# A change to a kernel

A Trainium2 kernel in raw Bass. Each change is traced through the code before it is run; then its result is given, and at the end why.

## The inputs

From the reference program:

~~~python
D_MODEL = 1024
BATCH = 1
SEQ = 512
DEPTH = 1
HEAD_DIM = 64
A_Q_HEADS = 8
A_KV_HEADS = 2
A_WINDOW = 128
B_GROUPS = ((128, 1), (512, 4), (2048, 16))
B_HEADS_PER_GROUP = 8
A_WIDTH = A_Q_HEADS * HEAD_DIM
B_WIDTH = B_HEADS_PER_GROUP * HEAD_DIM
N_BRANCHES = 2
N_BUCKETS = 32
MAX_DISTANCE = 1024
REL_HEADS = A_Q_HEADS + len(B_GROUPS) * B_HEADS_PER_GROUP
PROJ_SIZES = (A_WIDTH, A_KV_HEADS * HEAD_DIM, A_KV_HEADS * HEAD_DIM,
              len(B_GROUPS) * B_WIDTH, len(B_GROUPS) * B_WIDTH, len(B_GROUPS) * B_WIDTH,
              A_WIDTH, B_WIDTH, N_BRANCHES * D_MODEL)
IN_WIDTH = sum(PROJ_SIZES)
EPS = 1e-6
NEG_INF = -1e30
DEPTH_2 = 2
D_MIX = D_MODEL
A_HEADS = 4
A_WIDTH_2 = A_HEADS * HEAD_DIM
A_CHUNK = 128
B_HEADS = 8
B_DK = 64
B_DV = 64
B_WIDTH_2 = B_HEADS * B_DV
B_CONV = 4
B_CHUNK = 64
C_HEADS = 4
C_DK = 32
C_DV = 64
C_KEY = C_HEADS * C_DK
C_WIDTH = C_HEADS * C_DV
C_RANK = 16
C_TAU = 16.0
C_CHUNK = 64
D_FF = 2816
EPS_2 = 1e-5
def setup_inputs(seed=0):
    out = dict(first_inputs(seed))
    for name, value in second_inputs(seed + 1).items():
        if name != "x":
            out[name + "_2"] = value
    return out
def setup_inputs(seed=0):
    import zlib
    import numpy as np
    out = dict(_drawn_inputs(seed))
    spreads = {}
    factors = {'norm_gain': 8.0,
     'q_norm_a': 8.0,
     'k_norm_a': 8.0,
     'q_norm_b': 8.0,
     'k_norm_b': 8.0,
     'sink_a': 8.0,
     'b_merge': 8.0,
     'sgu_ln_g_2': 8.0,
     'sgu_ln_b_2': 58.326,
     'sgu_b_2': 3.52,
     'gdn_norm_g_2': 2.719,
     'gla_gate_up_2': 3.661,
     'gla_gate_b_2': 8.0,
     'gla_norm_g_2': 5.053}
    for name, (base, spread) in spreads.items():
        noise = np.random.default_rng([zlib.crc32(name.encode()), seed]).standard_normal(out[name].shape)
        drawn = base * np.exp(spread * noise) if base else spread * noise
        out[name] = jnp.asarray(drawn.astype(out[name].dtype))
    for name, factor in factors.items():
        out[name] = (out[name] * factor).astype(out[name].dtype)
    return out
~~~

## The kernel

This version passes the check below. Parts that the changes do not touch are left out, as marked.

~~~python
from contextlib import ExitStack
from itertools import chain
import numpy as np
import concourse.bass as bass
from concourse import mybir
F32 = mybir.dt.float32
F32R = mybir.dt.float32r
ALU = mybir.AluOpType
ACT = mybir.ActivationFunctionType
AXX = mybir.AxisListType.X
P = 128
TOK = 512
# ... lines 13 to 66 left out
def normed_by(n):
    return 1 + max(m for m, j in enumerate(QK) if tile_kind(j) in (("q", n), ("k", n - n % 2 if n < 4 else n)))
def v_tile(n):
    return max(j for j in range(2 * PROJ) if tile_kind(j) == ("v", 0 if n < 4 else n - n % 2))
def slots():
    steps = [(6, 7), (8, 9), (10, 11)] + [(12 + 3 * i, 13 + 3 * i, 14 + 3 * i) for i in range(13)]
    share, last = {}, {0: -5, 1: -5, 2: -4, 3: -3, 4: -2, 5: -1}
    for n, tiles in enumerate(steps):
# ... lines 75 to 86 left out
SHARE, LAST = slots()
# ... lines 88 to 101 left out
def bias_constants():
    out = np.zeros((P, 2048), np.float32)
    r = np.arange(512)
    for t, (stride, mid) in enumerate(((1, 255), (4, 127))):
        out[buckets((r - mid) * stride), 512 * t + r] = 1
    for g, (mid, step) in enumerate(((255, 1), (255, 1), (127, 1), (127, 4))):
# ... lines 108 to 111 left out
def const_columns():
# ... lines 113 to 127 left out
    put("head_rows", (r[:, None] // 64 == np.arange(32)[None, :] % 2) / 64.0)
# ... lines 129 to 153 left out
SIGNALS = {
# ... lines 155 to 160 left out
    "bias_consts_in": "constants of the bias rows",
# ... lines 162 to 203 left out
    "head_ms": "mean squares of a group of tiles, by token",
    "head_std": "root",
    "head_rstd": "reciprocal",
    "head_spread": "a tile's reciprocals over its features",
# ... lines 208 to 218 left out
    "spatial_pool": "GpSimd: masked w, gain, bias",
    "spatial_pe": "mixed tokens of two heads",
    "spatial_std": "root of the variance",
    "spatial_dve": "VectorE: statistics, norm, bias",
# ... lines 223 to 238 left out
    "columns_negated": "negated columns (ahead of every use by the bias rows' signals)",
    "bias_ps": "bias rows in PSUM",
    "bias_row": "bias rows in SBUF",
    "bias_dram": "bias rows in DRAM",
# ... lines 243 to 254 left out
    "att_logits": "with bias, and their minimum (they are negated)",
# ... lines 256 to 299 left out
def program(nc, stream, pk, sg, consts, bias_consts, rel, p1, x_in, out):
    with ExitStack() as ctx:
# ... lines 302 to 333 left out
        tmp = sb("tmp", 168, [P, 6, TOK])
# ... lines 335 to 366 left out
        ps = nc.alloc_psum_tensor("ps", [P, 8, TOK], F32)
# ... lines 368 to 408 left out
        def C(name):
            a, w = CONST_AT[name]
            return const[:, a:a + w]
        sel = C("sel").rearrange("p (a b) -> p a b", a=PAIRS)
        seln = C("seln").rearrange("p (a b) -> p a b", a=2)
        head_mean2 = C("head_mean").rearrange("p (b i) -> p b i", b=2)[:, :, 0]
        def bc(v, n=NCH):
            return v.unsqueeze(1).to_broadcast([P, n, v.shape[1]])
        def col(v):
            return v.unsqueeze(2).to_broadcast([P, v.shape[1], CH])
        def chunks(v):
            return v.rearrange("p (c t) -> p c t", t=CH)
        landed = [sem("landed0"), sem("landed1")]
        evac = [sem("evac0"), sem("evac1")]
        s = {name: sem(name) for name in SIGNALS}
        block = ctx.enter_context(nc.Block())
        BASE_E = (BASE - MERGE0) // 2
        E0_PER = (OFF_DN1 + OFF_DN2 - OFF_IN) // 2
        N_CHUNKS = BASE + LAYERS * PER + 2
        def n_evac(l, p, off):
            n = (min(off, OFF_DN1) + (max(off - OFF_IN, 0) if off <= OFF_DN2 else OFF_DN2 - OFF_IN)) // 2
            if p:
                n += max(min(off, OFF_IN) - OFF_DN1, 0) // 2 + max(off - OFF_DN2, 0) // 2
            return l * (E0_PER + p * 2 * KT) + BASE_E + n
        def c_no(l, off):
            return l * PER + BASE + off
        def z_no(l, w):
            return l * 26 + (0, 9, 17)[w]
        def sq_no(l, w):
            return l * 17 + (0, 6, 11)[w]
        def eps_col(name):
            k = ("eps_ln", "eps2", "eps_l2").index(name)
            return cols[:, k:k + 1]
        IN_CQK, IN_AU, IN_ROWS, IN_CV, IN_AV, IN_CR, IN_QKV, IN_Z = 0, 1, 2, 3, 4, 5, 6, 12
        GROUPS, NORMED, FIRST = 4, 14, (0, 4, 8, 10)
        ROW_SLOTS = (4, 5, 2, 3)
        def norm_columns(l, pe, g, tiles, bank, src):
            for t in range(tiles):
                pe.wait_ge(s["head_square"], l * NORMED + FIRST[g] + t + 1)
                for m in range(4):
                    c = 16 * g + 8 * t + 2 * m
                    mm = nc.tensor.matmul(ps[:, bank, c:c + 2], tmp[:, src + t, m * P:(m + 1) * P], head_mean2, start=True, stop=True)
            mm.then_inc(s["head_ms"], 1)
        def norm_spread(l, pe, g, t, bank):
            pe.wait_ge(s["head_rstd"], l * GROUPS + g + 1)
            for m in range(4):
                for b in range(2):
# ... lines 456 to 465 stand in the diff
        def row_roots(l, act, g):
            act.wait_ge(s["head_ms"], l * GROUPS + g + 1)
            nc.scalar.activation(tmp[:, 0, :], ps[:, 5, :], ACT.Sqrt, scale=64.0, bias=eps_col("eps_l2")).then_inc(s["head_std"], 1)
        def row_reciprocals(l, dve, g):
            dve.wait_ge(s["head_std"], l * GROUPS + g + 1)
            nc.vector.reciprocal(tmp[:, 0, :], tmp[:, 0, :]).then_inc(s["head_rstd"], 1)
        def norm_squares(l, act, g, tiles, dst):
            if g:
                act.wait_ge(s["head_ms"], l * GROUPS + g)
            for t, tile in enumerate(tiles):
                nc.scalar.activation(tmp[:, dst + t, :], tile, ACT.Square).then_inc(s["head_square"], 1)
        def norm_roots(l, act, g, tiles, bank, scale, eps):
            c = slice(16 * g, 16 * g + 8 * tiles)
            act.wait_ge(s["head_ms"], l * GROUPS + g + 1)
            nc.scalar.activation(ncol[:, 0, c], ps[:, bank, c], ACT.Sqrt, scale=scale, bias=eps).then_inc(s["head_std"], 1)
        def norm_reciprocals(l, dve, g, tiles):
            c = slice(16 * g, 16 * g + 8 * tiles)
            dve.wait_ge(s["head_std"], l * GROUPS + g + 1)
            nc.vector.reciprocal(ncol[:, 1, c], ncol[:, 0, c]).then_inc(s["head_rstd"], 1)
        def norm_apply(l, dve, g, t, tile, factor, bank):
            dve.wait_ge(s["head_spread"], l * NORMED + FIRST[g] + t + 1)
            nc.vector.scalar_tensor_tensor(out=tile, in0=tile, scalar=factor, in1=ps[:, bank, :], op0=ALU.mult, op1=ALU.mult).then_inc(s["head_normed"], 1)
        def qk_tile(t):
            return qkv[:, t, :]
        def gla_at(c, h):
            a = 256 * (h // 2) + c // 2 * CH
            return ps[64 * (h % 2):64 * (h % 2) + 64, 6 + c % 2, a:a + CH]
        def between(l, pe, j, q):
            te = nc.tensor
            g = j - 8
            at = (j, q)
            if at == (IN_CV, 4):
                pe.wait_ge(evac[0], n_evac(l, 0, OFF_IN) + IN_ROWS // 2 + 1)
                te.matmul(ps[:, 4, :], params[64:80, PK_UP:PK_UP + P], rows[64:80, :], start=True, stop=True).then_inc(s["gla_logits"], 1)
            if at == (6, 2):
                pe.wait_ge(s["gate_dve"], l * 4 + 4)
                pe.wait_ge(s["gate_act"], l * 5 + 5)
                pe.sem_inc(s["apart_pe"], 1)
                for base_, bank in ((32, 4), (0, 5)):
                    for c in range(NCH):
                        for b in range(2):
                            mm = te.matmul(ps[64 * b:64 * b + 64, bank, c * PAIRS:(c + 1) * PAIRS], decay_sum[base_:base_ + 8, c * CH:(c + 1) * CH],
                                           seln[base_:base_ + 8, b, :], start=True, stop=True)
                mm.then_inc(s["columns_ps"], 1)
            if at in ((7, 2), (7, 3)):
                pe.wait_ge(*((s["gla_dve"], l * 16 + 6) if q == 2 else (s["gla_half"], l * 2 + 1)))
                for c in range(NCH):
                    for h in (0, 1) if q == 2 else (2, 3):
                        a = 256 * (h // 2) + c // 2 * CH
                        mm = te.matmul(ps[64 * (c % 2):64 * (c % 2) + 64, 6 + h % 2, a:a + CH], tmp[32 * h:32 * h + 32, 1, c * CH:(c + 1) * CH],
# ... lines 516 to 521 left out
            if at == (9, 1):
                norm_rows(l, pe, 0)
            if at == (11, 1):
                pe.wait_ge(s["head_normed"], l * NORMED + 4)
                norm_rows(l, pe, 1)
            if at == (8, 2):
                pe.wait_ge(s["gla_dve"], l * 16 + 7)
                pe.sem_inc(s["apart_pe"], 1)
                for t in range(4):
                    mm = te.transpose(ps[:, 5, t * P:(t + 1) * P], cqk[:, 1, t * P:(t + 1) * P], C("ident"))
# ... lines 532 to 552 left out
            if at == (11, 3):
                pe.wait_ge(s["head_std"], l * GROUPS + 2)
                norm_columns(l, pe, 2, 2, 5, 4)
            if at in ((9, 4), (10, 1)):
                pe.wait_ge(*((s["head_rstd"], l * GROUPS + 1) if q == 4 else (s["head_normed"], l * NORMED + 2)))
                pe.sem_inc(s["apart_pe"], 1)
                for a, bank in ((0, 4), (1, 5)) if q == 4 else ((2, 4), (3, 5)):
                    row_spread(l, pe, 0, a, bank)
            if at == (11, 4):
                pe.wait_ge(s["head_rstd"], l * GROUPS + 2)
                pe.wait_ge(s["head_std"], l * GROUPS + 3)
                pe.wait_ge(s["gla_out"], l * 4 + 4)
                pe.sem_inc(s["apart_pe"], 1)
                for a in range(4):
                    row_spread(l, pe, 1, a, 4 + a)
# ... lines 568 to 578 left out
            if at == (IN_Z, 1):
                pe.wait_ge(s["head_normed"], l * NORMED + 8)
                for t in range(2):
                    norm_spread(l, pe, 2, t, 6 + t)
# ... lines 583 to 592 left out
        def in_products_act(l, act, round_chunk):
            ac = nc.scalar
            into = {IN_AU: (au, ACT.Gelu_apprx_tanh), IN_AV: (av, ACT.Gelu_apprx_tanh), IN_CR: (cr, ACT.Silu)}
            for j in range(IN_Z):
# ... lines 597 to 614 left out
                if j == IN_CR:
                    act.wait_ge(s["gla_dve"], l * 16 + 3)
                    ac.activation(tmp[:, 0, :], bcum[:, :], ACT.Exp, scale=1 / 16).then_inc(s["gla_gate_act"], 1)
                    ac.activation(tmp[:, 1, :], bcum[:, :], ACT.Exp, scale=-1 / 16).then_inc(s["gla_gate_act"], 1)
                    ac.activation(gtA[:, :], chunks(bcum[:, :])[:, :, 63], ACT.Exp, scale=1 / 16).then_inc(s["gla_gate_act"], 1)
                    act.wait_ge(s["gla_dve"], l * 16 + 4)
                    ac.activation(tmp[:, 2, :], tmp[:, 2, :], ACT.Exp, scale=1 / 16).then_inc(s["gla_gate_act"], 1)
                    act.wait_ge(s["spatial_dve"], l * 16 + 8)
                    ac.activation(sgt[:, :], mv[:, :, 1], ACT.Sqrt, bias=eps_col("eps2")).then_inc(s["spatial_std"], 1)
# ... lines 624 to 640 left out
                if c == 4:
                    act.wait_ge(s["gla_out"], l * 4 + 4)
                    norm_squares(l, act, 2, [oA[:, 0, :], oA[:, 1, :]], 4)
                    norm_roots(l, act, 2, 2, 5, 1.0, eps_col("eps2"))
        def gates_act(l, act):
            ac = nc.scalar
            act.wait_ge(s["gla_logits"], l + 1)
            ac.activation(la[:, :], ps[:, 4, :], ACT.Abs, bias=params[:, PK_GB:PK_GB + 1]).then_inc(s["gla_gate_act"], 1)
            act.wait_ge(evac[0], n_evac(l, 0, OFF_IN) + IN_ROWS // 2 + 1)
            ac.activation(tmp[32:40, 3, :], rows[32:40, :], ACT.Abs, bias=params[32:40, PK_DT:PK_DT + 1]).then_inc(s["gate_act"], 1)
# ... lines 651 to 653 left out
            ac.activation(tmp[32:40, 3, :], tmp[32:40, 3, :], ACT.Exp, scale=-1.0).then_inc(s["gate_act"], 1)
            ac.activation(exp_a[32:40, 0:1], params[32:40, PK_ALOG:PK_ALOG + 1], ACT.Exp).then_inc(s["gate_act"], 1)
            act.wait_ge(s["gla_gate_act"], l * 7 + 2)
            ac.activation(la[:, :], la[:, :], ACT.Ln, bias=1.0).then_inc(s["gla_gate_act"], 1)
            act.wait_ge(s["gate_act"], l * 5 + 2)
            ac.activation(tmp[32:40, 3, :], tmp[32:40, 3, :], ACT.Ln, bias=1.0).then_inc(s["gate_act"], 1)
            ac.activation(decay_sum[0:8, :], rows[0:8, :], ACT.Sigmoid).then_inc(s["gate_act"], 1)
        def in_products_dve(l, dve, rest_chunk):
            ve = nc.vector
            a0 = l * 16
            for j in range(IN_Z):
# ... lines 665 to 712 left out
                if c in (2, 4):
                    row_reciprocals(l, dve, c // 2 - 1)
                if c == 1:
                    dve.wait_ge(s["gla_pe"], l * 4 + 1)
                    up4 = C("upper64").unsqueeze(1).to_broadcast([P, 4, CH])
# ... lines 718 to 726 left out
                if c == 4:
                    norm_reciprocals(l, dve, 2, 2)
            for t in range(2):
                norm_apply(l, dve, 2, t, oA[:, t, :], params[:, PK_LAN:PK_LAN + 1], 6 + t)
        def gates_dve(l, dve):
# ... lines 732 to 738 left out
            ve.tensor_tensor_scan(bcum[:, :], C("keep"), la[:, :], 0.0, ALU.mult, ALU.add).then_inc(s["gla_dve"], 1)
            dve.wait_ge(s["gla_dve"], a0 + 3)
            ve.tensor_tensor(chunks(tmp[:, 2, :]), chunks(bcum[:, :])[:, :, 63].unsqueeze(2).to_broadcast([P, NCH, CH]), chunks(bcum[:, :]),
# ... lines 742 to 745 left out
            ve.tensor_tensor(rows[32:40, :], rows[32:40, :], tmp[32:40, 3, :], ALU.add).then_inc(s["gate_dve"], 1)
# ... lines 747 to 749 left out
            ve.tensor_tensor_scan(decay_sum[32:40, :], C("keep")[32:40, :], rows[32:40, :], 0.0, ALU.mult, ALU.add).then_inc(s["gate_dve"], 1)
        def decayed_qk(l, dve):
# ... lines 752 to 754 left out
            ve.scalar_tensor_tensor(out=cqk[:, 0, :], in0=cqk[:, 0, :], scalar=32.0 ** -0.5, in1=tmp[:, 0, :], op0=ALU.mult, op1=ALU.mult).then_inc(s["gla_dve"], 1)
            ve.tensor_tensor(tmp[:, 1, :], tmp[:, 1, :], cqk[:, 1, :], ALU.mult).then_inc(s["gla_dve"], 1)
            dve.wait_ge(s["gla_gate_act"], l * 7 + 7)
            dve.wait_ge(s["gla_dve"], a0 + 6)
            ve.tensor_tensor(cqk[:, 1, :], cqk[:, 1, :], tmp[:, 2, :], ALU.mult).then_inc(s["gla_dve"], 1)
# ... lines 760 to 801 left out
        def mixer_pe(l, pe, chunk_q, out_early):
            te = nc.tensor
            d0 = l * PAIR_DVE * PAIRS
            def pair(pr):
# ... lines 806 to 817 left out
                else:
                    pe.wait_ge(s["head_normed"], l * NORMED + 10)
                    pe.wait_ge(s["head_std"], l * GROUPS + 3)
# ... lines 821 to 828 left out
            def turned(pr):
                pe.wait_ge(s["pair_dve"], d0 + pr * PAIR_DVE + 8)
                pe.sem_inc(s["apart_pe"], 1)
                for c in range(NCH):
                    for b in (0, 64):
                        mm = te.matmul(ps[b:b + 64, TURNED[pr], c * CH:(c + 1) * CH], tmp[b:b + 64, 4 + pr % 2, c * CH:(c + 1) * CH],
                                       C("eye64")[b:b + 64, :], start=True, stop=True)
                mm.then_inc(s["pair_turned"], 1)
            def by_token(src, pr, bank):
                for c in range(NCH):
                    for b in (0, 64):
                        mm = te.matmul(ps[b:b + 64, bank, c * CH:(c + 1) * CH], src[b:b + 64, pr, c * CH:(c + 1) * CH],
                                       C("eye64")[b:b + 64, :], start=True, stop=True)
# ... lines 842 to 882 left out
            def level(lev, last, first=False):
                for pr in range(PAIRS):
# ... lines 885 to 889 left out
                    for c in range(NCH):
                        for b in (0, 64):
                            mm = te.matmul(ps[b:b + 64, pr, c * CH:(c + 1) * CH], tmp[b:b + 64, pr, c * CH:(c + 1) * CH],
                                           Tm[b:b + 64, pr, c, :], start=True, stop=True)
                    mm.then_inc(s["level_x"], 1)
                for pr in range(PAIRS):
# ... lines 896 to 902 left out
                    for a, (lt, rt) in enumerate(((TT, Xb), (Xb, TT))):
# ... lines 904 to 951 left out
        def mixer_act(l, act, round_chunk):
# ... lines 953 to 955 left out
            def pair(pr):
                late = pr > 0
                act.wait_ge(s["pair_dve"], d0 + pr * PAIR_DVE - late + 2)
                ac.activation(tmp[:, 1, :], ps[:, 5, :], ACT.Exp).then_inc(s["pair_act"], 1)
                act.wait_ge(s["pair_dve"], d0 + pr * PAIR_DVE - late + 3)
                ac.activation(tmp[:, 2, :], tmp[:, 2, :], ACT.Exp).then_inc(s["pair_act"], 1)
            def gate(j):
                p = j % 2
                act.wait_ge(s["chunk_used"], n + j + 1)
                ac.activation(zs[:, 2 * p:2 * p + 2, :], ps[:, 2 * p:2 * p + 2, :], ACT.Silu).then_inc(evac[p], 1)
            def by_token(dst, pr, m, bank):
                act.wait_ge(s["by_token_ps"], l * 8 + m + 1)
                ac.activation(dst[:, pr], chunks(ps[:, bank, :]), ACT.Copy).then_inc(s["by_token_sb"], 1)
            pair(0)
            gate(IN_Z)
            round_chunk(n + IN_Z + 2, 0)
            pair(1)
            pair(2)
            by_token(vN, 0, 0, V_BANK[0])
            gate(IN_Z + 1)
            pair(3)
            mix_hi(l, act, ((0, au[:, 0, :], "spatial_done", 1), (1, au[:, 1, :], "spatial_done", 2), (6, cr[:, 0, :], "gla_done", 1), (7, cr[:, 1, :], "gla_done", 2)))
            for pr in range(1, PAIRS):
                by_token(vN, pr, pr, V_BANK[pr])
            for pr in range(PAIRS):
                act.wait_ge(s["mixed_lo"], l * 8 + pr + 1)
                by_token(kN, pr, 4 + pr, K_BANK[pr])
            act.wait_ge(s["pair_dve"], d0 + PAIR_DVE * PAIRS)
            ac.activation(gtot[:, :, :], glast[:, :, :], ACT.Exp).then_inc(s["factor_act"], 1)
            ac.activation(egN[:, :, :], gN[:, :, :], ACT.Exp).then_inc(s["factor_act"], 1)
            act.wait_ge(s["factor_dve"], l * 2 + 1)
            ac.activation(kdN[:, :, :], kdN[:, :, :], ACT.Exp).then_inc(s["factor_act"], 1)
            def level(lev):
                for pr in range(PAIRS):
                    act.wait_ge(s["level_x"], l * 20 + lev * 4 + pr + 5)
                    act.wait_ge(s["level_tx"], l * 20 + lev * 4 + pr + 1)
                    ac.activation(Xb[:, pr, :, :], chunks(ps[:, pr, :]), ACT.Copy).then_inc(s["level_x_sb"], 1)
            level(0)
            round_chunk(n + IN_Z + 3, 1)
            with act.Fori(1, 5) as lev:
                level(lev)
            for pr in range(PAIRS):
                act.wait_ge(s["wu_ps"], l * 8 + pr + 1)
                ac.activation(nwT[:, pr, :, :], chunks(ps[:, pr, :]), ACT.Copy, scale=-1.0).then_inc(s["w_sb"], 1)
            for c in range(NCH):
                act.wait_ge(s["rec_out"], l * 8 + c + 1)
                ac.activation(oT[:, :, c * CH:(c + 1) * CH], ps[:, 1 + c % 2, 0:256].rearrange("p (a t) -> p a t", t=CH), ACT.Copy).then_inc(s["rec_out_sb"], 1)
# ... lines 1003 to 1009 stand in the diff
            for k, src, name, n in tiles:
                act.wait_ge(s[name], l * {"spatial_done": 2, "delta_done": 4, "gla_done": 2}[name] + n)
                nc.scalar.activation(xh[:, k, :], src, ACT.Copy).then_inc(s["mixed_hi"], 1)
        def mix_rest(l, pool, tiles, n0):
            for m, (k, src) in enumerate(tiles):
                pool.wait_ge(s["mixed_hi"], l * 8 + n0 + m + 1)
                nc.gpsimd.tensor_tensor(xl[:, k, :], src, xh[:, k, :].bitcast(F32), ALU.subtract).then_inc(s["mixed_lo"], 1)
        def mixer_pool(l, pool):
            gp = nc.gpsimd
            for j in range(IN_Z):
                if j >= 2:
                    rest(pool, c_no(l, OFF_IN) + j + 2, j % 2)
                if j == 2:
                    pool.wait_ge(s["spatial_params_in"], l * 16 + 16)
                    gp.tensor_tensor(sgw, sgw, C("upper128").unsqueeze(1).to_broadcast([P, 4, P]), ALU.mult).then_inc(s["spatial_pool"], 1)
                if j == 6:
                    pool.wait_ge(s["spatial_dve"], l * 16 + 13)
                    gp.tensor_tensor(av[:, :, :], av[:, :, :], sgp[:, SG_G:SG_G + 256].unsqueeze(1).to_broadcast([P, 4, 256]), ALU.mult).then_inc(s["spatial_pool"], 1)
                    pool.wait_ge(s["spatial_pool"], l * 3 + 2)
                    gp.tensor_tensor(av[:, :, :], av[:, :, :], sgp[:, SG_B:SG_B + 256].unsqueeze(1).to_broadcast([P, 4, 256]), ALU.add).then_inc(s["spatial_pool"], 1)
            for pr in range(PAIRS):
                d0 = l * PAIR_DVE * PAIRS + pr * PAIR_DVE
                if pr == 3:
                    mix_rest(l, pool, ((0, au[:, 0, :]), (1, au[:, 1, :]), (6, cr[:, 0, :]), (7, cr[:, 1, :])), 0)
                if pr < 3:
                    pool.wait_ge(s["pair_dve"], d0 + 5)
                    gp.tensor_tensor(pT[:, pr], pT[:, pr], bc(C("upper64")), ALU.mult).then_inc(s["pair_pool"], 1)
                pool.wait_ge(s["pair_dve"], d0 + 8)
                gp.tensor_tensor(TT[:, pr], bc(C("eye64")), chunks(tmp[:, 4 + pr % 2, :]), ALU.subtract).then_inc(s["pair_pool"], 1)
                if pr == 3:
                    gp.tensor_tensor(pT[:, pr], pT[:, pr], bc(C("upper64")), ALU.mult).then_inc(s["pair_pool"], 1)
            a0 = CONST_AT["upT2"][0]
            def masks(lev):
                for pr in range(PAIRS):
                    pool.wait_ge(s["level_x"], l * 20 + lev * 4 + pr + 1)
                    pool.sem_inc(s["apart_pool"], 1)
                    gp.tensor_tensor(chunks(tmp[:, pr, :]), LT[:, pr], bc(const[:, lev * 64 + a0:lev * 64 + a0 + 64]), ALU.mult).then_inc(s["level_l"], 1)
            def by_token(v, pr):
                return v[:, :, pr].unsqueeze(2).to_broadcast([P, NCH, CH])
            for lev in range(PAIRS):
                if lev:
                    masks(lev)
                else:
                    pool.wait_ge(s["by_token_sb"], l * 8 + 8)
                    pool.wait_ge(s["factor_dve"], l * 2 + 2)
# ... lines 1055 to 1063 left out
        def mixer_dve(l, dve):
            ve = nc.vector
            d0 = l * PAIR_DVE * PAIRS
            def first_t(pr):
                dve.wait_ge(s["pair_turned"], l * 4 + pr + 1)
                ve.tensor_tensor(Tm[:, pr], bc(C("eye64")), chunks(ps[:, TURNED[pr], :]), ALU.subtract).then_inc(s["pair_dve"], 1)
            for pr in range(PAIRS):
# ... lines 1071 to 1077 left out
                ve.tensor_tensor(chunks(tmp[:, 0, :]), R, col(gN[:, :, pr]), ALU.subtract).then_inc(s["pair_dve"], 1)
# ... lines 1079 to 1082 left out
                ve.tensor_scalar(tmp[:, 2, :], tmp[:, 0, :], 0.0, None, ALU.min).then_inc(s["pair_dve"], 1)
# ... lines 1084 to 1086 left out
                ve.tensor_tensor(qT[:, pr, :], qT[:, pr, :], tmp[:, 1, :], ALU.mult).then_inc(s["pair_dve"], 1)
                dve.wait_ge(s["pair_act"], a1 + 2)
                ve.tensor_tensor(pT[:, pr], qk, chunks(tmp[:, 2, :]), ALU.mult).then_inc(s["pair_dve"], 1)
                ve.tensor_tensor(chunks(tmp[:, 3, :]), chunks(tmp[:, 2, :]), bR, ALU.mult).then_inc(s["pair_dve"], 1)
                done(6 + late)
                ve.tensor_tensor(LT[:, pr], chunks(tmp[:, 3, :]), kk, ALU.mult).then_inc(s["pair_dve"], 1)
                done(7 + late)
                if pr >= 2:
                    dve.wait_ge(s["pair_pool"], (l * PAIRS + pr) * 2 - 2)
                ve.tensor_tensor(chunks(tmp[:, 4 + pr % 2, :]), LT[:, pr], bc(C("upT1")), ALU.mult).then_inc(s["pair_dve"], 1)
                if pr == 0:
                    dve.wait_ge(s["head_normed"], l * NORMED + 10)
                    for a in range(2):
                        ve.tensor_tensor(cr[:, a, :], cr[:, a, :], oA[:, a, :], ALU.mult).then_inc(s["gla_done"], 1)
            first = CONST_AT["upT2"][0]
            def mask(pr):
                dve.wait_ge(s["level_x"], l * 20 + pr + 1)
                ve.tensor_tensor(chunks(tmp[:, pr, :]), LT[:, pr], bc(const[:, first:first + 64]), ALU.mult).then_inc(s["level_l"], 1)
            mask(0)
            mask(1)
            first_t(PAIRS - 1)
            ve.memset(state[:, 0], 0.0).then_inc(s["rec_state"], 1)
            k0 = l * 2
            ve.tensor_tensor(kdN[:, :, :], glast[:, :, :], gN[:, :, :], ALU.subtract).then_inc(s["factor_dve"], 1)
            mask(2)
            mask(3)
            dve.wait_ge(s["factor_act"], l * 3 + 2)
            ve.tensor_tensor(bgN[:, :, :], bN[:, :, :], egN[:, :, :], ALU.mult).then_inc(s["factor_dve"], 1)
            def level(lev, last):
                for pr in range(PAIRS):
                    dve.wait_ge(s["level_tx"], l * 20 + lev * 4 + pr + 5)
                    for a, M in enumerate((Tm, TT)):
                        if a or not last:
                            ve.tensor_tensor(M[:, pr], M[:, pr], chunks(ps[:, 4 + 2 * (pr % 2) + a, :]), ALU.subtract).then_inc(s["level_t"], 1)
            with dve.Fori(0, 4) as lev:
                level(lev, False)
            level(4, True)
            for pr in range(PAIRS):
                dve.wait_ge(s["wu_ps"], l * 8 + 4 + pr + 1)
                ve.tensor_copy(u_own[:, pr, :, :], chunks(ps[:, 4 + pr, :])).then_inc(s["u_sb"], 1)
            dve.wait_ge(s["u_sb"], l * 4 + 4)
            for c in range(NCH):
                dve.wait_ge(s["rec_u"], l * 8 + c + 1)
                if c:
                    dve.wait_ge(s["rec_out"], l * 8 + c)
                ve.tensor_tensor(unew[:, :, :], u_own[:, :, c, :], ps[:, 0, 0:256].rearrange("p (a t) -> p a t", t=CH), ALU.add).then_inc(s["rec_unew"], 1)
                dve.wait_ge(s["rec_state"], l * 9 + c + 1)
                if c:
                    dve.wait_ge(s["rec_decayed"], l * 8 + c)
                ve.tensor_tensor(tmp[:, 0, 0:256].rearrange("p (a t) -> p a t", t=CH), state[:, c % 2], gtot[:, c, :].unsqueeze(2).to_broadcast([P, PAIRS, CH]),
                                 ALU.mult).then_inc(s["rec_decayed"], 1)
                dve.wait_ge(s["rec_decayed"], l * 8 + c + 1)
# ... lines 1139 to 1145 stand in the diff
                ve.tensor_tensor(oT[:, pr, :], oT[:, pr, :], zs[:, pr, :], ALU.mult).then_inc(s["delta_done"], 1)
        def view(v, r):
            return v.rearrange("p (l r) -> p r l", r=r)
        def own(v, r):
            return v.rearrange("p (r l) -> p r l", r=r)
        def tiled(v, r):
            return view(v, r) if r == 4 else v.rearrange("p (a l) -> p a l", l=P)
        def back(v):
            return v.rearrange("p (a l) -> p a l", l=P)[:, :, ::-1]
        def gate_tile(i):
            return zg[:, i, :] if i < 6 else zg_far[:, i - 6, :]
        def unit(u):
            n, h, i = u // 8, 2 * (u // 8 % 4) + u % 2, u % 8 // 2
            return n, ORDER[n // 4], h, i
        def key_tiles(g, i):
            return [j for j in (i - 1, i, i + 1) if 0 <= j < 4] if WIDE[g] else [i]
        def norm_bank(m):
            return 2 + m % 2 if m < 2 else 2
        def probs_bank(v):
            return (6, 3)[v % 2]
        def bias_of(g, h, i):
            if not WIDE[g]:
                return (bias_near, bias_far)[g == 3][:, h, :]
            a = P if i == 0 else 0
            return bias_wide[:, h, a:a + P * len(key_tiles(g, i))]
        def rest(pool, n, p):
            pool.wait_ge(s["chunk_hi"], n + 1)
            pool.wait_ge(s["chunk_lo"], n)
            nc.gpsimd.tensor_tensor(wl[:, p, :], raw[:, p, :], wh[:, p, :].bitcast(F32), ALU.subtract).then_inc(s["chunk_lo"], 1)
        def block1_pool(pool):
            gp = nc.gpsimd
            pool.dma_start(rel_table[0:32, :], rel).then_inc(s["rel_in"], 16)
            pool.dma_start(params1[:, :], p1).then_inc(s["first_params_in"], 16)
            for k in H_POOL:
                pool.wait_ge(s["h_tile_hi"], k + 1)
                gp.tensor_tensor(xl[:, k, :], h_new[:, k % 4, :], xh[:, k, :].bitcast(F32), ALU.subtract).then_inc(s["h_tile_lo"], 1)
            pool.wait_ge(s["bias_row"], 2)
            for o in range(2):
                pool.dma_start(bias_dram[2 * o:2 * o + 2].rearrange("g h r -> (g h) r"), bias_rows[0:16, o, :]).then_inc(s["bias_dram"], 16)
            pool.wait_ge(s["bias_dram"], 32)
            def toeplitz(g, dst, m):
                src = bass.AP(bias_dram_t, g * 8 * 512, [[1, P], [512, 8], [1, m]])
                return pool.dma_start(dst[:, :, 0:m], src)
            toeplitz(0, bias_wide, 384).then_inc(s["bias_wide"], 16)
            toeplitz(2, bias_near, P).then_inc(s["bias_near"], 16)
# ... lines 1191 to 1225 left out
        def block1_act(act, round_chunk):
# ... lines 1227 to 1231 left out
            ac.activation(exp_root[:, :], cols[:, 0:1], ACT.Sqrt)
# ... lines 1233 to 1239 left out
            ac.activation(rms[:, 0, :], ps[:, 5, 0:4], ACT.Sqrt, bias=eps_col("eps_l2")).then_inc(s["rms_x"], 1)
# ... lines 1241 to 1271 left out
            def root(m):
# ... lines 1273 to 1275 left out
                ac.activation(bsq[:, 2 + m % 2, :], ps[:, norm_bank(m), :], ACT.Sqrt, bias=eps_col("eps_l2")).then_inc(s["qk_std"], 1)
            for q in range(-2, SLOTS + 3):
# ... lines 1278 to 1287 left out
                if q == SLOTS + 1:
                    act.wait_ge(s["stat_step"], 6)
                    ac.activation(stat_exps[:, :, :], stat_exps[:, :, :], ACT.Exp).then_inc(s["stat_exp"], 1)
                    ac.activation(denominators[:, 0, :], shared[:, 0, :], ACT.Exp, bias=params1[:, P1_SINK:P1_SINK + 1]).then_inc(s["stat_exp"], 1)
                if 0 <= q < SLOTS:
                    for u in (2 * q, 2 * q + 1):
# ... lines 1294 to 1299 left out
                        ac.activation(probs[:, u % 3, 0:w], logits[:, u % 2, 0:w], ACT.Exp, scale=-1.0, bias=neg_max[:, g, c:c + 1],
# ... lines 1301 to 1318 left out
            for m, (kind, f, b) in enumerate(MERGE):
# ... lines 1320 to 1323 left out
                if kind == "gate":
                    if f >= 2 and b == 0:
                        act.wait_ge(s["merge_step"], 2 * f - 2)
                    for t in range(2):
                        c = P1_BM + 8 * b + 2 * f + t
                        ac.activation(merge[:, 2 * (f % 2) + b, t, :], ps[:, 2 * p + t, :], ACT.Sigmoid, bias=params1[:, c:c + 1]).then_inc(
# ... lines 1330 to 1347 left out
        def block1_dve(dve, rest_chunk):
# ... lines 1349 to 1470 left out
            for m, (kind, f, b) in enumerate(MERGE):
# ... lines 1472 to 1496 left out
        def block1_pe(pe):
# ... lines 1498 to 1506 left out
            for t in range(4):
                mm = te.matmul(ps[:, 7, t * P:(t + 1) * P], rms[:, 1, t:t + 1].to_broadcast([P, P]), C("ident"), start=True, stop=True)
# ... lines 1509 to 1519 left out
            def features(n, kk, rh, rl, dst, w0, width, block):
                p = n % 2
                steps = [(w, r, k) for k in range(kk) for w, r in ((wh, rh), (wh, rl), (wl, rh))]
                for m, (w, r, k) in enumerate(steps):
                    mm = te.matmul(dst, w[:, p, w0 + k * block:w0 + k * block + P], r(k), start=(m == 0), stop=(m == len(steps) - 1))
                return mm
            def h_first():
                pe.wait_ge(s["chunk_lo"], 1)
                for k in range(KT):
                    pe.wait_ge(*h_low_done(k))
                    for t in range(2):
                        for a, (w, r) in enumerate(((wh, xh), (wh, xl), (wl, xh))):
# ... lines 1532 to 1544 left out
            def h_tiles():
                for j in range(2, TILES):
# ... lines 1547 to 1554 left out
                    if kind == "v":
# ... lines 1556 to 1559 left out
                        for tt in (2 * t, 2 * t + 1):
                            dst = ps[:, j % 2, w * (tt % 2):w * (tt % 2) + w]
                            for k in range(KT):
                                hi, lo = value_parts(a, r, k, tt)
                                for m, (x_, w_) in enumerate(((hi, wh), (lo, wh), (hi, wl))):
# ... lines 1565 to 1569 left out
                    else:
                        for k in range(KT):
                            for m, (w_, x_) in enumerate(((wh, xh), (wh, xl), (wl, xh))):
# ... lines 1573 to 1577 left out
            def head_mean(m):
# ... lines 1579 to 1581 left out
                te.matmul(ps[:, norm_bank(m), :], C("head_mean"), bsq[:, m % 2, :], start=True, stop=True).then_inc(s["qk_ms"], 1)
            def statistics():
# ... lines 1584 to 1588 left out
                for kind, src in enumerate((maxima, sums_of)):
                    for g in range(4):
                        for i in range(4):
                            dst = ps[32 * i:32 * i + 32, 4 + kind, g * P:(g + 1) * P]
                            if VIEW[g] == 1:
                                c = 32 * g + 8 * i
                                mm = te.matmul(dst, src[:, c:c + 32], C("flip"), start=True, stop=True)
                            else:
                                for r in range(4):
                                    c = 32 * g + 8 * r
                                    mm = te.matmul(dst.rearrange("p (l r) -> p r l", r=4)[:, r], src[:, c:c + 32], C("flip")[:, 32 * i:32 * i + 32], start=True, stop=True)
# ... lines 1600 to 1610 left out
            for q in range(SLOTS + 2):
                if q >= 2:
# ... lines 1613 to 1620 left out
                    for a, j in enumerate(js):
# ... lines 1622 to 1629 left out
                if 1 <= q < SLOTS + 1:
# ... lines 1631 to 1633 left out
                    for v in two:
# ... lines 1635 to 1638 left out
                        for a in range(len(key_tiles(g, i))):
                            mm = te.transpose(ps[:, probs_bank(v), a * P:(a + 1) * P], probs[:, v % 3, a * P:(a + 1) * P], C("ident"))
# ... lines 1641 to 1643 left out
                if q < SLOTS:
# ... lines 1645 to 1651 left out
                    for a, j in enumerate(js):
# ... lines 1653 to 1678 left out
            for m, (kind, f, b) in enumerate(MERGE):
# ... lines 1680 to 1697 left out
            for j in range(4):
                begin(n)
                if j == 0:
                    for k in range(KT):
                        if k % 2 == 0:
                            pe.wait_ge(s["merge_lo"], k // 2 + 1)
                        for t in range(2):
                            c = 256 * k + P * t
                            for a, (w, r) in enumerate(((wh, merge_h), (wh, merge_l), (wl, merge_h))):
# ... lines 1707 to 1761 left out
        def _(act):
# ... lines 1763 to 1790 left out
            def root_table(l):
                ac.activation(exp_root[:, :], cols[:, 0:1], ACT.Sqrt)
# ... lines 1793 to 1799 left out
            def norm(l, w):
                n = l * 3 + w
                act.wait_ge(s["ln_column"], n * 4 + 3)
                ac.activation(lncol[:, 2, :], lncol[:, 1, :], ACT.Sqrt, bias=eps_col("eps_ln")).then_inc(s["ln_std"], 1)
                c = PK_LN + 16 * w + 8
                def whole(k):
                    ac.activation(x[:, k, :], zn[:, k, :], ACT.Identity, bias=params[:, c + k:c + k + 1]).then_inc(s["ln_x"], 1)
                for k in range(KT):
                    act.wait_ge(s["ln_scaled"], n * 8 + k + 1)
                    ac.activation(xh[:, k, :], zn[:, k, :], ACT.Identity, bias=params[:, c + k:c + k + 1]).then_inc(s["ln_hi"], 1)
# ... lines 1810 to 2010 left out
        def _(pe):
            te = nc.tensor
            def accumulate(dst, ks, wslice, rh, rl, start, stop):
# ... lines 2014 to 2016 left out
                for m, (w, r, k) in enumerate(steps):
                    mm = te.matmul(dst, wslice(w, k), r(k), start=(start and m == 0), stop=(stop and m == len(steps) - 1))
                return mm
            def chunk_t(l, off, i, p, cols=256, order=range(KT), ready=None):
                n = c_no(l, off) + i
                pe.wait_ge(s["chunk_lo"], n + 1)
                if ready:
                    for m, k in enumerate(order):
                        ready(k)
                        for j in range(cols // P):
                            cs = slice(k * cols + j * P, k * cols + (j + 1) * P)
                            for a, (w, r) in enumerate(((wh, xh), (wh, xl), (wl, xh))):
# ... lines 2029 to 2048 left out
            def chunk_n(l, off, i, p):
                n = c_no(l, off) + i
                pe.wait_ge(s["chunk_lo"], n + 1)
                for t in range(4):
                    steps = [(xx, w, k) for k in range(KT) for xx, w in ((xh, wh), (xl, wh), (xh, wl))]
                    dst = ps[:, 2 * p + t // 2, 256 * (t % 2):256 * (t % 2) + 256]
                    for m, (a, w, k) in enumerate(steps):
# ... lines 2056 to 2088 left out
            def shift(l, w):
                pe.wait_ge(s["z_sum"], z_no(l, w) + 5)
                te.matmul(shift_ps, C("feat_mean"), zacc[:, :], start=True, stop=True).then_inc(s["ln_shift"], 1)
            def by_token(m, v, first, last):
                for t in range(4):
                    mm = te.matmul(col_ps[:, 4 * m + t:4 * m + t + 1], v[:, t * P:(t + 1) * P], C("feat_mean")[:, 0:1], start=first and m == 0 and t == 0, stop=last and m == 1 and t == 3)
# ... lines 2095 to 2100 left out
            def busy(n):
                for _ in range(n):
                    te.matmul(shift_ps[:, 0:P], C("ident"), C("feat_mean"), start=True, stop=True)
# ... lines 2104 to 2114 left out
            def norm(l, w):
# ... lines 2116 to 2122 left out
                for m, dst, name, ready in ((0, mean_ps, "ln_mean", 1), (3, rstd_ps, "ln_rstd", 4)):
                    pe.wait_ge(s["ln_column"], n * 4 + ready)
                    for t in range(4):
                        mm = te.matmul(dst[:, t * P:(t + 1) * P], lncol[:, m, t:t + 1].to_broadcast([P, P]), C("ident"), start=True, stop=True)
                    mm.then_inc(s[name], 1)
                busy(12)
            def first_apart(off):
                n = c_no(0, off)
                ready = normed(0, 0)
                for p in range(2):
                    pe.wait_ge(evac[p], n_evac(0, p, off))
                    pe.wait_ge(s["chunk_lo"], n + p + 1)
                    for k in range(KT):
                        if p == 0:
                            ready(k)
                        for j in range(2):
                            c = 256 * k + P * j
                            for a, (w, r) in enumerate(((wh, xh), (wh, xl), (wl, xh))):
                                mm = te.matmul(ps[:, 2 * p + j, :], w[:, p, c:c + P], r[:, k, :], start=(k == 0 and a == 0), stop=(k == KT - 1 and a == 2))
                    mm.then_inc(s["chunk_used"], 1)
            def first_two(l, off, ready):
# ... lines 2144 to 2147 left out
                def products(p, k):
                    for j in range(2):
                        c = 256 * k + P * j
                        for a, (w, r) in enumerate(((wh, xh), (wh, xl), (wl, xh))):
# ... lines 2152 to 2163 left out
            pe.sem_inc(s["level_x"], 4)
            pe.sem_inc(s["level_tx"], 4)
            block1_pe(pe)
            for l in range(LAYERS):
                if l == 0:
                    first_apart(OFF_UP1)
                else:
                    first_two(l, OFF_UP1, normed(l, 0))
                with pe.Fori(1, UP // 2) as i:
                    up(l, 0, i, OFF_UP1)
                pe.wait_ge(s["hidden_lo"], l * 22 + 7)
                pe.wait_ge(evac[0], n_evac(l, 0, OFF_DN1))
                pe.sem_inc(s["apart_pe"], 1)
                down(l, 0, OFF_DN1)
                norm(l, 0)
                first_two(l, OFF_IN, normed(l, 1))
                in_products_pe(l, pe, chunk_t, chunk_n, chunk_q)
                def out_half(n, ks=range(4)):
                    for _ in out_steps(n, ks):
                        pass
                def out_steps(n, ks=range(4)):
                    m, i = divmod(n, 4)
                    h, t = OUT_HALVES[n]
                    if i == 0 and ks[0] == 0:
                        pe.wait_ge(s["chunk_lo"], c_no(l, OFF_OUT) + m + 1)
                    if n == 0:
                        pe.wait_ge(s["u_sb"], l * 4 + 4)
                        pe.wait_ge(s["mixed_lo"], l * 8 + 4)
                        pe.sem_inc(s["apart_pe"], 1)
                    if OUT_BANK[t] == 3 and h == 0 and ks[0] == 0:
                        pe.wait_ge(s["rec_state"], l * 9 + 9)
                    for kk in ks:
                        k = OUT_K[h][kk]
                        if n == OUT_HALVES.index((1, 0)):
                            pe.wait_ge(s["mixed_lo"], l * 8 + 4 + kk + 1)
                        c = 512 * i + P * kk
                        for a, (w, r) in enumerate(((wh, xh), (wh, xl), (wl, xh))):
                            mm = te.matmul(ps[:, OUT_BANK[t], :], w[:, m % 2, c:c + P], r[:, k, :], start=(h == 0 and kk == 0 and a == 0), stop=(h == 1 and kk == 3 and a == 2))
                            if kk == 3 and a == 2:
                                if i == 3:
                                    mm.then_inc(s["chunk_used"], 1)
                                elif n in (9, 13, 14):
                                    mm.then_inc(s["out_tile"], 1)
                            yield
                early = chain(out_steps(0), out_steps(1))
                mixer_pe(l, pe, chunk_q, early)
# ... lines 2210 to 2221 stand in the diff
                out_half(7)
                out_half(8)
                out_half(9)
                out_half(10)
                out_half(11, (0, 1))
                shift(l, 1)
                out_half(11, (2, 3))
                for n in (12, 13, 14):
                    out_half(n)
                out_half(15)
                norm(l, 1)
                first_two(l, OFF_UP2, normed(l, 2))
                with pe.Fori(1, UP // 2) as i:
                    up(l, 1, i, OFF_UP2)
                pe.wait_ge(s["hidden_lo"], l * 22 + 11 + 7)
                pe.wait_ge(evac[0], n_evac(l, 0, OFF_DN2))
                pe.sem_inc(s["apart_pe"], 1)
                down(l, 2, OFF_DN2)
                norm(l, 2)
def blocks(w, cols):
    k, n = w.shape
    return w.reshape(k // P, P, n // cols, cols).transpose(2, 1, 0, 3).reshape(n // cols, P, k // P * cols)
def pad(c):
    out = np.zeros(c.shape[:2] + (2048,), c.dtype)
    out[:, :, :c.shape[2]] = c
    return out
def up_chunks(w1, w3):
    return np.stack([blocks(w1, 256), blocks(w3, 256)], 1).reshape(-1, P, 2048)
def down_chunks(w2):
    b = w2.reshape(2, FT // 2, P, KT, P).transpose(3, 0, 2, 1, 4).reshape(2 * KT, P, FT // 2 * P)
    return pad(b)
def out_chunks(w):
    b = w.reshape(KT, P, KT, P)
    return np.stack([np.concatenate([b[k, :, t] for h, t in OUT_HALVES[4 * m:4 * m + 4] for k in OUT_K[h]], 1) for m in range(OUTP)])
def layer_chunks(a, l):
    w = a["w_in_2"][l]
    small = np.zeros((D, P), w.dtype)
    small[:, 64:80] = w[:, 3344:3360]
    small[:, 32:40] = w[:, 2568:2576]
    small[:, 0:8] = w[:, 2560:2568]
    order = [blocks(w[:, c:c + 256], 256) for c in (2576, 0)] + [pad(blocks(small, P))]
    order += [blocks(w[:, c:c + 256], 256) for c in (2832, 256, 3088, 512, 768, 1024, 1280, 1536, 1792, 2048, 2304)]
    return [up_chunks(a["ffn1_w1_2"][l], a["ffn1_w3_2"][l]), down_chunks(a["ffn1_w2_2"][l])] + order + [
        out_chunks(a["w_out_2"][l]), up_chunks(a["ffn2_w1_2"][l], a["ffn2_w3_2"][l]), down_chunks(a["ffn2_w2_2"][l])]
def layer_params(a, l):
    pk = np.zeros((P, NPK), np.float32)
    for w, (g, b) in enumerate((("ln1_g_2", "ln1_b_2"), ("ln2_g_2", "ln2_b_2"), ("ln3_g_2", "ln3_b_2"))):
# ... lines 2269 to 2303 left out
def first_params(a):
    p = np.zeros((P, 32), np.float32)
    p[:, 0:8] = a["norm_gain"][0].reshape(KT, P).T
    for m, name in enumerate(("q_norm_a", "k_norm_a", "q_norm_b", "k_norm_b")):
# ... lines 2308 to 2339 left out
~~~

## The check

Each version is built for the chip and then run in the instruction-level simulator with its race detector on. The run must end, and the outputs must be finite and agree with the reference within bounds. A version can fail by a data race, a semaphore race, a deadlock, NaN or inf, wrong values, a read of memory that it has not written, or a refusal by the build. The simulator fills memory that was never written with NaN and refuses most reads of bytes that still belong to an earlier tile.

## Change 1, to the kernel above

~~~diff
--- before.py
+++ after.py
@@ -456,10 +456,10 @@
                     c = 16 * g + 8 * t + 2 * m + b
                     mm = nc.tensor.matmul(ps[64 * b:64 * b + 64, bank, m * P:(m + 1) * P], ncol[:, 1, c:c + 1].to_broadcast([P, 64]), C("ident"), start=True, stop=True)
             mm.then_inc(s["head_spread"], 1)
-        def norm_rows(l, pe, g):
+        def norm_rows(l, pe, g, slots=ROW_SLOTS, bank=5):
             pe.wait_ge(s["head_square"], l * NORMED + FIRST[g] + 4)
-            for a, m in enumerate(ROW_SLOTS):
-                mm = nc.tensor.matmul(ps[32 * a:32 * a + 32, 5, :], C("head_rows"), tmp[:, m, :], start=True, stop=True)
+            for a, m in enumerate(slots):
+                mm = nc.tensor.matmul(ps[32 * a:32 * a + 32, bank, :], C("head_rows"), tmp[:, m, :], start=True, stop=True)
             mm.then_inc(s["head_ms"], 1)
         def row_spread(l, pe, g, a, bank):
             nc.tensor.matmul(ps[:, bank, :], sel[32 * a:32 * a + 8, 0, :], tmp[32 * a:32 * a + 8, 0, :], start=True, stop=True).then_inc(s["head_spread"], 1)
@@ -1003,7 +1003,8 @@
             act.wait_ge(s["rec_out_sb"], l * 8 + 8)
             act.wait_ge(s["rec_state"], l * 9 + 9)
             norm_squares(l, act, 3, [oT[:, pr, :] for pr in range(PAIRS)], 1)
-            norm_roots(l, act, 3, 4, 2, 1.0, eps_col("eps2"))
+            act.wait_ge(s["head_ms"], l * GROUPS + 4)
+            ac.activation(tmp[:, 0, :], ps[:, 2, :], ACT.Sqrt, bias=eps_col("eps2")).then_inc(s["head_std"], 1)
             mix_hi(l, act, [(2 + pr, oT[:, pr, :], "delta_done", pr + 1) for pr in range(PAIRS)])
         def mix_hi(l, act, tiles):
             act.wait_ge(s["chunk_used"], c_no(l, OFF_OUT))
@@ -1139,7 +1140,7 @@
                 dve.wait_ge(s["rec_increment"], l * 8 + c + 1)
                 ve.tensor_tensor(state[:, (c + 1) % 2], tmp[:, 0, 0:256].rearrange("p (a t) -> p a t", t=CH), ps[:, 3, 0:256].rearrange("p (a t) -> p a t", t=CH),
                                  ALU.add).then_inc(s["rec_state"], 1)
-            norm_reciprocals(l, dve, 3, 4)
+            row_reciprocals(l, dve, 3)
             for pr in range(PAIRS):
                 norm_apply(l, dve, 3, pr, oT[:, pr, :], params[:, PK_GN:PK_GN + 1], 1)
                 dve.wait_ge(s["head_normed"], l * NORMED + 10 + pr + 1)
@@ -2210,12 +2211,12 @@
                 for _ in early:
                     pass
                 out_half(2, (0, 1))
-                norm_columns(l, pe, 3, 4, 2, 1)
+                norm_rows(l, pe, 3, (1, 2, 3, 4), 2)
                 out_half(2, (2, 3))
                 for pr in range(PAIRS):
                     if pr:
                         pe.wait_ge(s["head_normed"], l * NORMED + 10 + pr)
-                    norm_spread(l, pe, 3, pr, 1)
+                    row_spread(l, pe, 3, pr, 1)
                     out_half(3 + pr // 2, (0, 1) if pr % 2 == 0 else (2, 3))
                 out_half(5)
                 out_half(6)
~~~

### Trace

1. The diff, hunk by hunk.
 - `norm_rows` gains `slots=ROW_SLOTS` and `bank=5`. Its matmuls go to `ps[32a:32a+32, bank, :]` from `tmp[:, m, :]`.
 - `mixer_act` tail: `norm_roots(l, act, 3, 4, 2, ...)` becomes a wait on `head_ms` and a Sqrt of `ps[:, 2, :]` into `tmp[:, 0, :]`, incrementing `head_std`.
 - `mixer_dve`: `norm_reciprocals(l, dve, 3, 4)` becomes `row_reciprocals(l, dve, 3)`, in place on `tmp[:, 0, :]`, incrementing `head_rstd`.
 - PE: `norm_columns(l, pe, 3, 4, 2, 1)` becomes `norm_rows(l, pe, 3, (1, 2, 3, 4), 2)`.
 - PE: `norm_spread(l, pe, 3, pr, 1)` becomes `row_spread(l, pe, 3, pr, 1)`, writing bank 1.

2. Does the new default form of `norm_rows` alter groups 0 and 1? The calls `norm_rows(l, pe, 0)` and `norm_rows(l, pe, 1)` take slots (4, 5, 2, 3) and bank 5, as before. This closes at once.

3. Group 3 statistics. ACT squares `oT[:, pr, :]` with `dst=1`, so tiles 0 to 3 land in `tmp` slots 1 to 4. With l = 0, `head_square` ends at 10 + 4 = 14. `norm_rows` waits for `l * NORMED + FIRST[3] + 4` = 14, so all four slots are complete. Matmul a = 0 reads slot 1 into partitions 0:32, a = 3 reads slot 4 into 96:128. All 128 partitions and 512 columns of bank 2 are written before `head_ms` reaches 4. The old column form wrote columns 48:80 only. Is the wider write safe against the recurrence output in bank 2? ACT reads bank `1 + c % 2` until `rec_out_sb` is 8, and ACT waits for that value ahead of the squares, so the write follows those reads.

4. Are the numbers meant by the new scaling right? `head_rows` is `(r // 64 == col % 2) / 64.0`, so row 32a holds the mean square of head 0 of tile a and row 32a + 1 that of head 1. `row_roots` multiplies by 64 to recover a sum. The new Sqrt has no scale and adds `eps2`, which matches the old `scale=1.0, eps2`. The mean form is kept.

5. ACT writes `tmp[:, 0, :]`. Who used that slot last? DVE writes `tmp[:, 0, 0:256]` for each chunk and reads it in the state add, which increments `rec_state`. With c = 7 the last add brings `rec_state` from 8 to 9 (the memset gave 1). ACT holds `act.wait_ge(s["rec_state"], l * 9 + 9)` before its squares, so the Sqrt write is after the last DVE read. The mask matmuls that read slot 0 lie before the recurrence. The operands are legal: ScalarE reads a whole PSUM bank and writes SBUF.

6. DVE: `row_reciprocals(l, dve, 3)` waits for `head_std` >= 4. The increments are one per group (two from `row_roots`, one from group 2, one here), so 4 is this Sqrt. The reciprocal follows the root. It raises `head_rstd` to 4.

7. The last PE hunk. The old `norm_spread` opened with

 `pe.wait_ge(s["head_rstd"], l * GROUPS + g + 1)`

 which for g = 3, l = 0 is 4. The new callee is only

 `nc.tensor.matmul(ps[:, bank, :], sel[32 * a:32 * a + 8, 0, :], tmp[32 * a:32 * a + 8, 0, :], ...)`

 with an increment of `head_spread` and no wait. For groups 0 and 1 the callers supply it: at (9, 4) PE waits for `head_rstd` 1, and at (11, 4) for `head_rstd` 2. Does the new caller supply one for group 3?

8. First trip, pr = 0: the PE stream is `norm_rows`, `out_half(2, (2, 3))`, then, since `if pr:` is false, directly `row_spread(l, pe, 3, 0, 1)`. Could `out_half(2, (2, 3))` hold a covering wait? In `out_steps`, n = 2 gives m = 0, i = 2. The `chunk_lo` wait needs i = 0. The `u_sb` and `mixed_lo` waits need n = 0. The `rec_state` wait needs `ks[0] == 0`, and ks begins at 2. The remaining one, `mixed_lo` at `OUT_HALVES.index((1, 0))`, would wait for `mixed_lo` 4 + kk + 1, which comes from the `delta_done` tiles and thus from this very spread. In the passing code such a wait at n = 2 would have blocked for ever, so n = 2 is not that index. No wait covers the reciprocal.

9. What stands between? PE finishes `norm_rows` and goes on with six fp32r-style products for two k tiles. In the meantime ACT must wait for `head_ms`, run a 512-column Sqrt, and DVE must wait for `head_std` and run a 512-column reciprocal. PE then reads `tmp[0:8, 0, :]`. The reader on PE and the writers on ACT and DVE are joined only by `head_ms`, which goes from PE to ACT. Nothing comes back. The Trainium skill's architecture overview says engines run in parallel and synchronize only through semaphores, so queue order on PE gives nothing here.

10. Middle and last trips: pr = 1 waits for `head_normed` 11, pr = 3 for 13. Those increments come from `norm_apply` on DVE, which follows the reciprocal in the DVE stream, so by value those trips are behind the reciprocal. The fault is confined to pr = 0. There `norm_apply` on DVE waits for `head_spread` 11, which PE grants early, with a spread built from whatever slot 0 then holds.

11. Is the spread's selection right otherwise? `sel[32a:32a+8, 0, :]` picks pair 0's rows at base 32a, the same operand as in groups 0 and 1 for a = 0 to 3. Bank 1 is free for the same reason as bank 2: ACT's last read of it precedes the squares. Repeated writes of bank 1 come after `head_normed` waits, so `norm_apply` has read the prior spread.

12. Could the run stop or be refused before this? Each count (`head_ms` 4, `head_std` 4, `head_rstd` 4, `head_spread` 14) is still reached, so no deadlock. No tensor grew. Wrong values may follow from the stale read, but the unordered pair is there on every schedule: the PE read of `tmp[0:8, 0, :]` against the ACT Sqrt write and the DVE reciprocal write. The forecast is that the race detector reports this access first.

Verdict before the run: it fails with a data race (chance of passing: 3 in 100).

### Result

The version failed with a data race.

~~~text
RaceCondition: Single-core race (core 0)
WRITE(tmp_73) without proper synchronization with prior op READ(tmp_73) which is PE instruction #7399, but this WRITE is only synchronized with PE instructions through #7392.
Prior Instruction I-12460 :  PE Matmult out=[dt.float32@ps_set+512:[[4096, 128], [1, 512]]] in=[dt.float32@tmp_73_set:[[3072, 8], [1, 512]], dt.float32@cst_64_set+1696:[[2216, 8], [1, 128]]] start_tensor_calc=True stop_tensor_calc=True tile_size=(32, 128) tile_position=(0, 0)  update:S[head_spread]++1
Current Instruction I-2397 : ACT Activation wait:S[head_ms]>=R[Activation_tmp_2151] out=[dt.float32@tmp_73_set:[[3072, 128], [1, 512]]] in=[dt.float32@ps_set+1024:[[4096, 128], [1, 512]], dt.float32@cols_104_set+1:[[8, 128], [1, 1]], 1, 0] func=ActivationFunctionType.Sqrt  update:S[head_std]++1
~~~

## Trying a fix

Steps 7 to 9 found it: PE #7399 is the first `row_spread` reading `tmp_73`, six products after #7392, `norm_rows`'s last matmul; I-2397 is the ACT Sqrt, ordered only through `head_ms`. PE must wait for `head_rstd` after `out_half(2, (2, 3))`; later trips follow in PE order.

~~~diff
--- before.py
+++ after.py
@@ -2214,4 +2214,5 @@
                 norm_rows(l, pe, 3, (1, 2, 3, 4), 2)
                 out_half(2, (2, 3))
+                pe.wait_ge(s["head_rstd"], l * GROUPS + 4)
                 for pr in range(PAIRS):
                     if pr:
~~~

The fourth `head_rstd` of a layer follows the reciprocal, which follows the Sqrt, so the first spread reads finished rows. It is the wait the old `norm_spread` made at this place. Its chain needs only `norm_rows`, already issued, so no deadlock arises. It also covers ACT's read of bank 2. What remains is a hidden fault, likely only in a left-out user of `tmp` slot 0 or in a bank's reuse. Chance of passing: 90 in 100.

The patched version passed the check.

The pass confirms that ordering the first group 3 spread behind `head_rstd` 4 clears the race, and no hidden fault showed; the patched version was not run on a chip. The patch cures the fault and adds no more order than needed: the wait stands after `out_half(2, (2, 3))`, so those products may still overlap the Sqrt and reciprocal. The change is kept whole, and the printed `row_spread` callers for groups 0 and 1 need no mending.

## Why change 1 failed

The Trainium skill's architecture overview gives the deciding rule: engines synchronize only through semaphores. Before the change, `norm_spread` protected these lines with its own wait on `head_rstd`; `row_spread` leaves that to its caller. DVE's in-place reciprocal was unordered with the first spread too. A chip could be harmed as well (not run): the spread could take leftover recurrence data or roots instead of reciprocals, and feed them to `norm_apply`.

The trace in hindsight. Steps 7 and 8 decided it: the wait that went with `norm_spread`, then the search of `out_steps` for n = 2 that found no covering wait. Step 8 ruled out n = 2 as `OUT_HALVES.index((1, 0))` by a deadlock argument, since that table's lines are left out; the missing order in the message bears it out. The patched version's pass, with the same `norm_rows` and `row_spread` calls, settles the doubts of steps 3, 4, 5 and 11 about banks 2 and 1, scaling and slot 0, for the simulator only.

To carry over. When a call is replaced by a sibling helper, compare the waits inside the two bodies; if the new one lacks a wait that its operands still need, check that every caller supplies that wait or another order that covers it, the first trip of a loop guarded by `if pr:` included.
